# A change to a kernel

A Trainium2 kernel in Tile for eight cores. Each change is traced through the code before it is run; then its result is given, and at the end why.

## The inputs

From the reference program:

~~~python
D_MODEL = 1024
BATCH = 1
SEQ = 512
DEPTH = 2
GRID_W = 64
CHUNK = 128
EPS = 1e-6
MIX_WIDTH = D_MODEL
RET_HEADS = 8
RET_DH = (MIX_WIDTH // 2) // RET_HEADS
RET_WIDTH = RET_HEADS * RET_DH
ROPE_BASE = 10000.0
NA_HEADS = 8
NA_DH = (MIX_WIDTH // 2) // NA_HEADS
NA_WIDTH = NA_HEADS * NA_DH
NA_WIN_R = 8
NA_WIN_C = 16
NA_QBLK = 16
AB_IN_DIM = 4 * RET_WIDTH + 3 * NA_WIDTH
SSD_INNER = 2 * D_MODEL
SSD_HEADDIM = 64
SSD_HEADS = SSD_INNER // SSD_HEADDIM
SSD_GROUPS = 4
SSD_HPG = SSD_HEADS // SSD_GROUPS
SSD_STATE = 128
SSD_CONV = 5
SSD_XBC = SSD_INNER + 2 * SSD_GROUPS * SSD_STATE
SSD_IN_DIM = SSD_INNER + SSD_XBC + 2 * SSD_HEADS
FFN_DIM = 2816
FFN_CONV = 3
N_EVEN = (DEPTH + 1) // 2
N_ODD = DEPTH // 2
kernel_name = 'hybrid_retention_natten_ssd_encoder'
~~~

The reference program's inputs, by name, type and shape, before any split over the cores:

~~~text
x: bfloat16 [1, 512, 1024]
norm_mix_pre: bfloat16 [2, 1024]
norm_mix_post: bfloat16 [2, 1024]
norm_ffn_pre: bfloat16 [2, 1024]
norm_ffn_post: bfloat16 [2, 1024]
ab_w_in: bfloat16 [1, 1024, 3584]
ab_ret_decay_logit: bfloat16 [1, 2, 8]
ab_ret_gn_g: bfloat16 [1, 512]
ab_na_rpb: bfloat16 [1, 8, 15, 31]
ab_w_out: bfloat16 [1, 1024, 1024]
c_w_in: bfloat16 [1, 1024, 5184]
c_conv_w: bfloat16 [1, 5, 3072]
c_conv_b: bfloat16 [1, 3072]
c_dt_bias: bfloat16 [1, 2, 32]
c_a_log: bfloat16 [1, 2, 32]
c_d_skip: bfloat16 [1, 32]
c_norm_g: bfloat16 [1, 2048]
c_w_out: bfloat16 [1, 2048, 1024]
ffn_w_up: bfloat16 [2, 1024, 5632]
ffn_conv_w: bfloat16 [2, 3, 5632]
ffn_conv_b: bfloat16 [2, 5632]
ffn_w_down: bfloat16 [2, 2816, 1024]
~~~

## The kernel

This version passes the check below. Parts that the changes do not touch are left out, as marked.

~~~python
import math
import numpy as np
import ml_dtypes
import concourse.bass as bass
from concourse import mybir
BF = mybir.dt.bfloat16
F32 = mybir.dt.float32
AF = mybir.ActivationFunctionType
ALU = mybir.AluOpType
AX = mybir.AxisListType
G = [list(range(8))]
ALL = ("core_a", "core_b", "hbm")
EPS = 1e-6
S = 512
D = 1024
FT = [(0, 128), (128, 128), (256, 96)]
NEG = -1e30
def input_shard_spec():
    return {
        "ab_ret_decay_logit": (None, None, ALL),
        "ab_ret_gn_g": (None, ALL),
        "ab_na_rpb": (None, ALL, None, None),
        "c_dt_bias": (None, None, ALL),
        "c_a_log": (None, None, ALL),
        "c_d_skip": (None, ALL),
        "c_norm_g": (None, ALL),
        "c_w_out": (None, ALL, None),
        "ffn_w_down": (None, ALL, None),
    }
# ... lines 30 to 37 stand in the diff
    cos, sin = np.cos(ang), np.sin(ang)
    c["rope"] = np.stack([np.concatenate([cos, cos], 0), np.concatenate([-sin, sin], 0)], 1).astype(bf)
# ... lines 40 to 48 stand in the diff
            sel[qcp, qr, 16 * qr + 15 - qcp] = 8.0
    c["nasel"] = sel.astype(bf)
    valid = np.zeros((128, 3, 8, 32), np.float32)
    for pat, b in enumerate((0, 1, 3)):
        c0 = 16 * b
        k0 = min(max(c0 - 8, 0), 32)
        for qc in range(16):
            qa = c0 + qc
            cs = min(max(qa - 8, 0), 48)
# ... lines 58 to 74 stand in the diff
    nc = tc.nc
    pid = nc.partition_id()
    grp = pid // 2
    out = outs[0]
    V, A, P, T, SY = nc.vector, nc.scalar, nc.gpsimd, nc.tensor, nc.sync
    cst = {k: nc.inline_tensor(v, name="k_" + k) for k, v in _consts().items()}
    def bc(ap, n):
        return ap.unsqueeze(len(ap.shape)).broadcast_to(list(ap.shape) + [n])
    from contextlib import ExitStack
    with ExitStack() as es:
# ... lines 85 to 87 left out
        def sb(shape, dt, name, tag=None, bufs=1):
            if tag is None:
                return pool_[0].tile(shape, dt, name=name)
            return wp.tile(shape, dt, name=name, tag=tag, bufs=bufs)
        def mm(shape=None, dt=F32):
            return pp.tile(shape or [128, 512], dt, name="mm", tag="mm", bufs=5)
        def aux(shape=None, dt=F32):
            return pp.tile(shape or [128, 512], dt, name="aux", tag="aux", bufs=3)
        evn = [0]
        def evac(o, i):
            evn[0] += 1
            if evn[0] % 2:
                A.copy(o, i)
            else:
                V.tensor_copy(o, i)
        m0es = ExitStack()
        m0 = m0es.enter_context(tc.sbuf_pool(name="m0", bufs=1))
        def sm0(shape, dt, name):
            return m0.tile(shape, dt, name=name)
# ... lines 107 to 118 stand in the diff
        wV = sm0([128, 8, 2, 64], BF, "wV")
# ... lines 120 to 162 stand in the diff
            for h in range(2):
                for kk in range(2):
                    SY.dma_start(out=wu[l][:, 4 * kk:4 * kk + 4, h],
# ... lines 166 to 217 stand in the diff
            T.transpose(gp[:, k], r3[:, 128 * k:128 * k + 128], ident[0:8, 0:8])
        V.tensor_copy(gt[:], gp[:])
        ssx = sm0([128, 4], F32, "ssx")
        rx = sm0([128, 4], F32, "rx")
        sqj = sm0([128, D], BF, "sqj")
        hn = xn
        hT = sm0([128, 8, S], BF, "hT")
        for t in range(4):
            A.activation(out=sqj[:], in_=xn[:, t], func=AF.Square, accum_out=ssx[:, t:t + 1])
            rstd_of(rx[:, t:t + 1], ssx[:, t:t + 1], 1.0 / D)
            V.tensor_scalar(out=hn[:, t], in0=xn[:, t], scalar1=rx[:, t:t + 1], scalar2=None, op0=ALU.mult)
# ... lines 229 to 239 stand in the diff
            T.transpose(xp[:, k], xo[:, 128 * k:128 * k + 128], ident[0:64, 0:64])
        V.tensor_copy(xres[:], xp[:])
        dlf = sm0([128, 4], F32, "dlf")
        V.tensor_copy(dlf[:, 0:2], dl[:])
        V.scalar_tensor_tensor(out=dlf[:, 2:4], in0=dlf[:, 0:2], scalar=-1.0, in1=dlf[:, 0:2], op0=ALU.mult, op1=ALU.min)
        A.activation(out=dlf[:, 2:4], in_=dlf[:, 2:4], func=AF.Exp)
        A.activation(out=dlf[:, 2:4], in_=dlf[:, 2:4], func=AF.Ln, bias=1.0)
        lg = sm0([128, 2], F32, "lg")
        V.scalar_tensor_tensor(out=lg[:], in0=dlf[:, 0:2], scalar=0.0, in1=dlf[:, 2:4], op0=ALU.min, op1=ALU.subtract)
        V.tensor_scalar(out=lg[:, 1:2], in0=lg[:, 1:2], scalar1=-1.0, scalar2=None, op0=ALU.mult)
        dm1 = sm0([128, 896], F32, "dm1")
        V.tensor_scalar(out=dm1[:], in0=dist[:], scalar1=lg[:, 0:1], scalar2=None, op0=ALU.mult)
        V.scalar_tensor_tensor(out=dm1[:], in0=dist[:], scalar=lg[:, 1:2], in1=dm1[:], op0=ALU.mult, op1=ALU.min)
        dmat = sm0([128, 896], F32, "dmat")
        ln8 = sm0([128, 1], F32, "ln8")
        P.memset(ln8[:], -math.log(8.0))
        A.activation(out=dmat[:], in_=dm1[:], func=AF.Exp, bias=ln8[:])
        nab = sm0([128, 3, 256], BF, "nab")
        for pat, w0 in enumerate((0, -8, -16)):
# ... lines 259 to 266 stand in the diff
                T.matmul(ps[:], w[:, k].rearrange("p a b -> p (a b)"), hT[:, k], start=k == 0, stop=k == 7)
        aT = sm0([128, S], BF, "aT")
        bT = sm0([128, S], BF, "bT")
        A.copy(aT[0:64], pA[0:64])
# ... lines 271 to 273 left out
        gs = sm0([128, 4, 64], F32, "gs")
        pV = mm([128, 4, 128])
        for t in range(4):
            for k in range(8):
# ... lines 278 to 287 stand in the diff
        pN = mm()
        for k in range(8):
            T.matmul(pN[0:64], wN[:, k], hT[:, k], start=k == 0, stop=k == 7)
        nvw = sm0([64, 4, 8, 32], BF, "nvw")
        for b in range(4):
            evac(nvw[:, b], pN[0:64].rearrange("p (r c) -> p r c", c=64)[:, :, K0[b]:K0[b] + 32])
        pW = mm([128, 8, 64], BF)
        for w in range(8):
            T.transpose(pW[:, w], nvw[:, w // 2, 4 * (w % 2):4 * (w % 2) + 4].rearrange("p a b -> p (a b)"), ident[0:64, 0:64])
        A.copy(vw[:], pW[:])
# ... lines 298 to 304 stand in the diff
            V.tensor_tensor(out=s1[:], in0=sw[:], in1=rope[:, 1], op=ALU.mult)
            o = sm0([64, S], BF, "rot" + nm)
            V.tensor_tensor(out=o[:], in0=c1[:], in1=s1[:], op=ALU.add)
            qk.append(o)
        qr_, kr_ = qk
        yT = sb([128, S], BF, "yT")
        wt = sm0([128, 4, S], BF, "wt")
        for l in range(4):
            ps = mm()
            T.matmul(ps[:], kr_[:, 128 * l:128 * l + 128], qr_[:], start=True, stop=True)
            V.tensor_tensor(out=wt[:, l], in0=ps[:], in1=dmat[:, 384 - 128 * l:896 - 128 * l], op=ALU.mult)
# ... lines 316 to 320 left out
        V.tensor_reduce(out=mu[:], in_=pY[:], axis=AX.X, op=ALU.add)
        V.tensor_scalar(out=mu[:], in0=mu[:], scalar1=1.0 / 64, scalar2=None, op0=ALU.mult)
        yc = sm0([128, 4, 64], F32, "yc")
        V.tensor_tensor(out=yc[:], in0=pY[:], in1=bc(mu[:], 64), op=ALU.subtract)
        sq = sm0([128, 4, 64], F32, "sq")
        V.tensor_tensor(out=sq[:], in0=yc[:], in1=yc[:], op=ALU.mult)
        var = sm0([128, 4], F32, "var")
        V.tensor_reduce(out=var[:], in_=sq[:], axis=AX.X, op=ALU.add)
        rstd_of(var[:], var[:], 1.0 / 64)
        V.tensor_tensor(out=yc[:], in0=yc[:], in1=gs[:], op=ALU.mult)
        yr = sm0([128, 4, 64], BF, "yr")
# ... lines 332 to 338 stand in the diff
        pr = sm0([128, 4, 256], BF, "pr")
        for hb in range(2):
            ps = mm([128, 2, 256])
# ... lines 342 to 348 stand in the diff
                b = 2 * hb + i
                A.activation(out=pr[:, b], in_=ps[:, i], func=AF.Exp, scale=0.125, bias=mx[:, b:b + 1], accum_out=sm[:, b:b + 1])
# ... lines 351 to 357 stand in the diff
        pO = mm([128, 4, 64])
        for b in range(4):
            for hf in range(2):
                T.matmul(pO[:, b], prT[:, 2 * b + hf], vw[:, 2 * b + hf], start=hf == 0, stop=hf == 1)
        V.reciprocal(sm[:], sm[:])
# ... lines 363 to 370 stand in the diff
            for hf in range(2):
                src = sb([128, 8, 4, 64], BF, f"s{idx}{hf}", f"s{hf}", 1)
                dst = sb([128, 8, 4, 64], BF, f"d{idx}{hf}", f"d{hf}", 1)
                for d in range(4):
                    dt = 4 * hf + d
                    ps = mm()
                    for n, (lf, r) in enumerate(kparts):
                        T.matmul(ps[:], lf(dt), r, start=n == 0, stop=n == len(kparts) - 1)
                    evac(src[:, :, d], ps[:].rearrange("p (s t) -> p s t", s=8))
                with tc.collective(replica_groups=G, shared_outs=[dst[:]], sems=1, stream=f"a{hf}") as cc:
                    (rs,) = cc.sems
                    inc = cc.remote_dma_broadcast_einops(dst[:].rearrange("p r d t -> p r (d t)"), src[:].rearrange("p r d t -> p r (d t)"), remote_sem=rs, rearrange="R p S f -> S p R f")
                    cc.wait_inc(rs, inc, acquire=[dst[:]])
                recvs.append(dst)
            mg = sb([128, 8, 64], F32, f"mg{idx}", "mg", 2)
            sqb = sb([128, 8, 64], BF, f"sqb{idx}", "sqb", 2)
            pss = aux([128, 64])
# ... lines 388 to 440 stand in the diff
            P.memset(us[:, :, S + 1:S + 2], 0.0)
            act = sb([128, 3, S], BF, f"act{l}", "act", 1)
            gl = sb([128, 3, S], BF, f"gl{l}", "gl", 1)
            for i, (o, n) in enumerate(FT):
                for h in range(2):
# ... lines 446 to 466 stand in the diff
        cp = aux([128, 4, 8], BF)
        for i in range(4):
            T.transpose(cp[:, i], r2[:, 128 * i:128 * i + 128], ident[0:8, 0:8])
        V.tensor_copy(ct[:], cp[:])
# ... lines 471 to 477 stand in the diff
        V.tensor_copy(spf[:, 0:2], sp[:, 0:2])
        V.tensor_copy(spf[:, 2, 0:4], sp[:, 2, 0:4])
        nA = sb([128, 8], F32, "nA")
# ... lines 481 to 494 stand in the diff
        for i in range(4):
# ... lines 496 to 502 stand in the diff
        cT_ = sb([128, S], BF, "cTs")
        for i, o in ((2, bT_), (3, cT_)):
            ps = mm()
            for tap in range(5):
                T.matmul(ps[:], dgc[:, i, tap], us[:, i, tap:tap + S], start=tap == 0, stop=tap == 4)
            A.activation(out=o[:], in_=ps[:], func=AF.Silu, bias=ct[:, i, 5:6])
        for t in range(4):
            ps = mm([128, 384])
            for i in range(3):
                for tap in range(5):
                    T.matmul(ps[:, 128 * i:128 * i + 128], us[:, i, 128 * t + tap:128 * t + tap + 128], dgc[:, i, tap], start=tap == 0, stop=False)
# ... lines 514 to 519 stand in the diff
        A.activation(out=dt_[:], in_=dt_[:], func=AF.Ln, bias=1.0)
        V.scalar_tensor_tensor(out=dt_[:], in0=dtr[:], scalar=0.0, in1=dt_[:], op0=ALU.max, op1=ALU.add)
        la = sb([128, 4, 8], F32, "la")
        V.scalar_tensor_tensor(out=la[:], in0=dt_[:], scalar=-1.0, in1=nA[:].unsqueeze(1).broadcast_to([128, 4, 8]), op0=ALU.mult, op1=ALU.mult)
        pcs = aux([128, 2, 4, 8])
        T.matmul(pcs[:, 0].rearrange("p a b -> p (a b)"), tri[:], la[:].rearrange("p a b -> p (a b)"), start=True, stop=True)
        T.matmul(pcs[:, 1].rearrange("p a b -> p (a b)"), ones32[:], la[:].rearrange("p a b -> p (a b)"), start=True, stop=True)
# ... lines 527 to 530 left out
        V.tensor_tensor(out=cs[:, :, 4:8], in0=pcs[:, 0, :, 4:8], in1=la[:, :, 4:8], op=ALU.subtract)
        ea = sb([128, 2, 4, 8], F32, "ea")
        V.tensor_copy(ea[:, 0], cs[:])
        V.tensor_tensor(out=ea[:, 1], in0=tot[:], in1=cs[:], op=ALU.subtract)
        A.activation(out=ea[:], in_=ea[:], func=AF.Exp)
        et = sb([128, 4, 8], F32, "et")
        A.activation(out=et[:], in_=tot[:], func=AF.Exp)
        nb = sb([128, 4, 8], F32, "nb")
        V.tensor_scalar(out=nb[:, :, 0:4], in0=cs[:, :, 0:4], scalar1=-1.0, scalar2=None, op0=ALU.mult)
        V.tensor_copy(nb[:, :, 4:8], cs[:, :, 4:8])
# ... lines 541 to 553 stand in the diff
            T.matmul(ps[:, 128 * t:128 * t + 128], bT_[:, 128 * t:128 * t + 128], cT_[:, 128 * t:128 * t + 128], start=True, stop=True)
        A.copy(qks[:], ps[:])
        wf = sb([128, 8, S], BF, "wf")
# ... lines 557 to 565 stand in the diff
        xv = xs[:].rearrange("p t (h d) -> p t h d", h=4)
        vs = sb([128, 5, 4, 256], BF, "vs")
        tl = sb([128, 4, 8], F32, "tl")
        V.tensor_tensor(out=tl[:, :, 0:4], in0=dt_[:, :, 0:4], in1=ea[:, 1, :, 0:4], op=ALU.mult)
        V.tensor_tensor(out=tl[:, :, 4:8], in0=dt_[:, :, 4:8], in1=ea[:, 0, :, 4:8], op=ALU.mult)
        for n, sc in enumerate((dt_[:, :, 0:4], dt_[:, :, 4:8], tl[:, :, 0:4], tl[:, :, 4:8])):
            e = V if n % 2 == 0 else P
            for t in range(4):
                e.tensor_tensor(out=vs[:, n, t].rearrange("p (h d) -> p h d", h=4), in0=xv[:, t], in1=bc(sc[:, t], 64), op=ALU.mult)
        for t in range(4):
            P.tensor_tensor(out=vs[:, 4, t].rearrange("p (h d) -> p h d", h=4), in0=xv[:, t], in1=bc(spf[:, 2, 0:4], 64), op=ALU.mult)
# ... lines 577 to 580 left out
        def state(dst, dstb, c, prev, src, vi, hcol):
            p_ = aux([128, 256])
# ... lines 583 to 585 left out
            else:
                V.tensor_tensor(out=dst[:, c].rearrange("p (h d) -> p h d", h=4), in0=dst[:, prev].rearrange("p (h d) -> p h d", h=4), in1=bc(et[:, src, hcol:hcol + 4], 64), op=ALU.mult)
                V.tensor_tensor(out=dst[:, c], in0=p_[:], in1=dst[:, c], op=ALU.add)
            P.tensor_copy(dstb[:, c], dst[:, c])
# ... lines 590 to 595 left out
        ys = sb([128, 4, 256], F32, "ys")
# ... lines 597 to 600 left out
        for t in range(4):
            tt = slice(128 * t, 128 * t + 128)
            py = mm([128, 256])
            for h in range(4):
# ... lines 605 to 611 stand in the diff
                    continue
                pi = aux([128, 256])
                T.matmul(pi[:], cT_[:, tt], hs[:, t], start=True, stop=True)
                V.tensor_tensor(out=yt[:, t].rearrange("p (h d) -> p h d", h=4), in0=pi[:].rearrange("p (h d) -> p h d", h=4), in1=bc(e0, 64), op=ALU.mult)
                V.tensor_tensor(out=yt[:, t], in0=cur[:] if cur is py else cur, in1=yt[:, t], op=ALU.add)
# ... lines 617 to 622 stand in the diff
            inc = cc.remote_dma_broadcast_einops(sse[:], ssy[:], remote_sem=rs, repeat="R p f -> S p R f")
            cc.wait_inc(rs, inc, acquire=[sse[:]])
        rg_ = sb([128, 4], F32, "rg_")
        ssp = sb([128, 2, 4], F32, "ssp")
        V.tensor_copy(ssp[:], sse[:, bass.ds(grp * 2, 2), :])
        V.tensor_tensor(out=rg_[:], in0=ssp[:, 0], in1=ssp[:, 1], op=ALU.add)
        rstd_of(rg_[:], rg_[:], 1.0 / 512)
        yn = sb([128, 4, 256], BF, "yn")
        for t in range(4):
            V.tensor_scalar(out=yn[:, t], in0=ys[:, t], scalar1=rg_[:, t:t + 1], scalar2=None, op0=ALU.mult)
        yT2 = wp.tile([128, 2, S], BF, name="yT2")
# ... lines 634 to 646 stand in the diff
            ps = mm([64, 4, 128])
            for d in range(4):
                T.transpose(ps[:, d], xres[:, 4 * hf + d], ident32[:])
            evac(fo[:, 512 * hf:512 * hf + 512], ps[:].rearrange("p a b -> p (a b)"))
        fe = sb([64, 8, D], BF, "fe")
        with tc.collective(replica_groups=G, shared_outs=[fe[:]], sems=1, stream="o") as cc:
            (rs,) = cc.sems
# ... lines 654 to 656 stand in the diff
~~~

## The check

Each version is built for the chip and then run in the instruction-level simulator with its race detector on. The run must end, and the outputs must be finite and agree with the reference within bounds. A version can fail by a data race, a semaphore race, a deadlock, NaN or inf, wrong values, a read of memory that it has not written, or a refusal by the build. The simulator fills memory that was never written with NaN and refuses most reads of bytes that still belong to an earlier tile. Tile gives a tile its slot at its first write; tiles of one tag take their slots in the order in which the code first writes them, while other ready work may be reordered; a deadlock over slots is found when the kernel is built.

## Change 1, to the kernel above

~~~diff
--- before.py
+++ after.py
@@ -30,8 +30,6 @@
 def _consts():
     c = {}
     bf = ml_dtypes.bfloat16
-    c["ident"] = np.eye(128, dtype=np.float32).astype(bf)
-    c["ident32"] = np.eye(128, dtype=np.float32)
     half = 32
     inv = 1.0 / (10000.0 ** (np.arange(half, dtype=np.float32) / half))
     ang = np.arange(S, dtype=np.float32)[None, :] * inv[:, None].astype(np.float32)
@@ -40,9 +38,6 @@
     perm = np.zeros((64, 64), np.float32)
     for i in range(64):
         perm[(i + 32) % 64, i] = 1.0
-    c["perm"] = perm.astype(bf)
-    p = np.arange(128)[:, None]
-    c["dist"] = (np.arange(896)[None, :] - 384 - p).astype(np.float32)
     sel = np.zeros((16, 8, 128), np.float32)
     for qr in range(8):
         for qcp in range(16):
@@ -58,17 +53,15 @@
             for kc in range(32):
                 if cs <= k0 + kc < cs + 16:
                     valid[qc::16, pat, :, kc] = 1.0
-    c["navalid"] = valid.reshape(128, 3, 256).astype(bf)
-    c["naneg"] = ((1.0 - valid) * NEG).reshape(128, 3, 256).astype(bf)
-    i = np.arange(128)
-    c["tri"] = (i[:, None] <= i[None, :]).astype(np.float32)
-    mf = np.where(i[:, None] <= i[None, :], 0.0, NEG)
-    mb = np.where(i[:, None] > i[None, :], 0.0, NEG)
-    c["smask"] = np.stack([np.tile(mf, (1, 4)), np.tile(mb, (1, 4))], 1).astype(bf)
-    s1 = np.zeros((24, 8, 128), np.float32)
+    pk = np.zeros((128, 288), np.float32)
+    pk[:, 0:128] = np.eye(128)
+    pk[0:64, 128:192] = perm
+    pk[:, 192:288] = ((1.0 - valid[:, :, 0]) * NEG).reshape(128, 96)
+    c["pack"] = pk.astype(bf)
+    s1 = np.zeros((96, 8, 128), np.float32)
     for r in range(8):
         for q in range(3):
-            s1[q * 8 + r, r, :] = 1.0 if r < 4 else -1.0
+            s1[q * 32 + r, r, :] = 1.0 if r < 4 else -1.0
     c["ssel"] = s1.astype(bf)
     return c
 def kernel(tc, ins, outs):
@@ -107,12 +100,17 @@
         def const(name, dt=BF, f=None):
             t = (f or sb)(list(cst[name].shape), dt, "c_" + name)
             return t
+        pack = const("pack")
+        ident = pack[:, 0:128]
+        perm = pack[0:64, 128:192]
+        SY.dma_start(out=pack[:], in_=cst["pack"][:])
         x = ins["x"]
         xn = sm0([128, 4, D], BF, "xn")
         for t in range(4):
             SY.dma_start(out=xn[:, t], in_=x[0, 128 * t:128 * t + 128, :])
-        ident = const("ident")
-        A.dma_start(out=ident[:], in_=cst["ident"][:])
+        r3 = sm0([8, D], BF, "r3")
+        for n, nm in enumerate(("norm_mix_pre", "norm_mix_post", "norm_ffn_pre", "norm_ffn_post")):
+            SY.dma_start(out=r3[2 * n:2 * n + 2, :], in_=ins[nm][:, :])
         w_in = ins["ab_w_in"]
         wA = sm0([128, 8, 2, 64], BF, "wA")
         wB = sm0([128, 8, 2, 64], BF, "wB")
@@ -120,43 +118,41 @@
         wN = sm0([128, 8, 64], BF, "wN")
         def wsec(s):
             return w_in[0].rearrange("(k p) (s c) -> p k s c", p=128, s=7)[:, :, s, :][:, :, bass.ds(pid * 64, 64)]
-        r3 = sm0([8, D], BF, "r3")
-        for n, nm in enumerate(("norm_mix_pre", "norm_mix_post", "norm_ffn_pre", "norm_ffn_post")):
-            A.dma_start(out=r3[2 * n:2 * n + 2, :], in_=ins[nm][:, :])
-        for dst, s in ((wA[:, :, 0], 0), (wA[:, :, 1], 4), (wB[:, :, 0], 1), (wB[:, :, 1], 5),
-                       (wV[:, :, 0], 2), (wN[:], 6), (wV[:, :, 1], 3)):
-            SY.dma_start(out=dst, in_=wsec(s))
+        def lw(dst, sec):
+            SY.dma_start(out=dst, in_=wsec(sec))
+        lw(wA[:, :, 0], 0)
+        lw(wA[:, :, 1], 4)
+        rope = const("rope", f=sm0)
+        SY.dma_start(out=rope[:], in_=cst["rope"][:])
+        lw(wB[:, :, 0], 1)
+        lw(wB[:, :, 1], 5)
         dl = sm0([128, 2], BF, "dl")
-        A.dma_start(out=dl[:], in_=ins["ab_ret_decay_logit"][0, :, :].rearrange("a b -> b a").broadcast_to([128, 2]))
-        rope = const("rope", f=sm0)
-        A.dma_start(out=rope[:], in_=cst["rope"][:])
-        perm = const("perm", f=sm0)
-        A.dma_start(out=perm[:], in_=cst["perm"][:])
-        dist = const("dist", F32, sm0)
-        A.dma_start(out=dist[:], in_=cst["dist"][:])
+        SY.dma_start(out=dl[:], in_=ins["ab_ret_decay_logit"][0, :, :].rearrange("a b -> b a").broadcast_to([128, 2]))
+        zr = sm0([1, 48], BF, "zr")
+        P.memset(zr[:], 0.0)
+        scr = nc.dram_tensor("rpb_pad", [1, 512], BF)
+        SY.dma_start(out=scr[:, 0:16], in_=zr[:, 0:16])
+        SY.dma_start(out=scr[:, 481:512], in_=zr[:, 0:31])
+        SY.dma_start(out=scr[:, 16:481], in_=ins["ab_na_rpb"][0, :, :, :].rearrange("a b c -> a (b c)"))
+        lw(wV[:, :, 0], 2)
+        lw(wN[:], 6)
+        lw(wV[:, :, 1], 3)
+        t2 = sm0([16, 15, 48], BF, "t2")
+        sa = scr[:, :]
+        SY.dma_start(out=t2[:], in_=bass.AP(tensor=sa.tensor, offset=sa.offset, ap=[[1, 16], [31, 15], [1, 48]]))
         nasel = const("nasel", f=sm0)
-        A.dma_start(out=nasel[:], in_=cst["nasel"][:])
-        navalid = const("navalid", f=sm0)
-        A.dma_start(out=navalid[:], in_=cst["navalid"][:])
-        naneg = const("naneg", f=sm0)
-        A.dma_start(out=naneg[:], in_=cst["naneg"][:])
-        t2 = sm0([16, 15, 48], BF, "t2")
-        P.memset(t2[:], 0.0)
-        for q in range(16):
-            (SY if q % 2 else A).dma_start(out=t2[q:q + 1, :, 16 - q:47 - q], in_=ins["ab_na_rpb"][0, :, :, :])
+        SY.dma_start(out=nasel[:], in_=cst["nasel"][:])
         gng = sm0([128, 64], BF, "gng")
-        A.dma_start(out=gng[:], in_=ins["ab_ret_gn_g"][0:1, :].broadcast_to([128, 64]))
-        xo = sm0([64, D], BF, "xo")
-        A.dma_start(out=xo[:], in_=x[0, bass.ds(pid * 64, 64), :])
+        SY.dma_start(out=gng[:], in_=ins["ab_ret_gn_g"][0:1, :].broadcast_to([128, 64]))
+        r1 = sb([8, 2, 352], BF, "r1")
+        for l in range(2):
+            SY.dma_start(out=r1[4 * l:4 * l + 3], in_=ins["ffn_conv_w"][l].rearrange("t (h c) -> t h c", h=2)[:, :, bass.ds(pid * 352, 352)])
+            SY.dma_start(out=r1[4 * l + 3:4 * l + 4], in_=ins["ffn_conv_b"][l:l + 1].rearrange("t (h c) -> t h c", h=2)[:, :, bass.ds(pid * 352, 352)])
         wo0 = sb([128, D], BF, "wo0")
         SY.dma_start(out=wo0[0:64, :], in_=ins["ab_w_out"][0, bass.ds(pid * 64, 64), :])
         SY.dma_start(out=wo0[64:128, :], in_=ins["ab_w_out"][0, bass.ds(pid * 64 + 512, 64), :])
-        r1 = sb([16, 352], BF, "r1")
-        for l in range(2):
-            for h in range(2):
-                o = 8 * l + 4 * h
-                A.dma_start(out=r1[o:o + 3, :], in_=ins["ffn_conv_w"][l, :, bass.ds(pid * 352 + 2816 * h, 352)])
-                A.dma_start(out=r1[o + 3:o + 4, :], in_=ins["ffn_conv_b"][l:l + 1, bass.ds(pid * 352 + 2816 * h, 352)])
+        xo = sm0([64, D], BF, "xo")
+        SY.dma_start(out=xo[:], in_=x[0, bass.ds(pid * 64, 64), :])
         wu = [sb([128, 8, 2, 352], BF, f"wu{l}") for l in range(2)]
         wd = [sb([128, 3, D], BF, f"wd{l}") for l in range(2)]
         def load_ffn(l):
@@ -166,52 +162,55 @@
                                  in_=ins["ffn_w_up"][l].rearrange("(k p) c -> p k c", p=128)[:, 4 * kk:4 * kk + 4, bass.ds(pid * 352 + 2816 * h, 352)])
             SY.dma_start(out=wd[l][:, 0:2, :], in_=ins["ffn_w_down"][l, 0:256, :].rearrange("(k p) c -> p k c", p=128))
             SY.dma_start(out=wd[l][0:96, 2, :], in_=ins["ffn_w_down"][l, 256:352, :])
+        r2 = sb([8, 512], BF, "r2")
+        P.memset(r2[:], 0.0)
+        crow = sb([1, 512], BF, "crow")
+        for lo, n, src in ((0, 256, pid * 256), (256, 128, grp * 128 + 2048), (384, 128, grp * 128 + 2560)):
+            SY.dma_start(out=r2[0:5, lo:lo + n], in_=ins["c_conv_w"][0, :, bass.ds(src, n)])
+            SY.dma_start(out=r2[5:6, lo:lo + n], in_=ins["c_conv_b"][0:1, bass.ds(src, n)])
+            SY.dma_start(out=crow[:, lo:lo + n], in_=ins["c_conv_b"][0:1, bass.ds(src, n)])
+        SY.dma_start(out=r2[6:7, 0:256], in_=ins["c_norm_g"][0:1, :])
         load_ffn(0)
         cw = ins["c_w_in"][0].rearrange("(k p) c -> p k c", p=128)
         wz = sb([128, 8, 264], BF, "wz")
         wx = sb([128, 8, 512], BF, "wx")
+        SY.dma_start(out=wz[:, :, 0:256], in_=cw[:, :, bass.ds(pid * 256, 256)])
+        SY.dma_start(out=wz[:, :, 256:260], in_=cw[:, :, bass.ds(pid * 4 + 5120, 4)])
+        SY.dma_start(out=wz[:, :, 260:264], in_=cw[:, :, bass.ds(pid * 4 + 5152, 4)])
         SY.dma_start(out=wx[:, :, 0:256], in_=cw[:, :, bass.ds(pid * 256 + 2048, 256)])
         SY.dma_start(out=wx[:, :, 256:384], in_=cw[:, :, bass.ds(grp * 128 + 4096, 128)])
         SY.dma_start(out=wx[:, :, 384:512], in_=cw[:, :, bass.ds(grp * 128 + 4608, 128)])
-        SY.dma_start(out=wz[:, :, 0:256], in_=cw[:, :, bass.ds(pid * 256, 256)])
-        SY.dma_start(out=wz[:, :, 256:260], in_=cw[:, :, bass.ds(pid * 4 + 5120, 4)])
-        SY.dma_start(out=wz[:, :, 260:264], in_=cw[:, :, bass.ds(pid * 4 + 5152, 4)])
+        sp = sb([128, 3, 8], BF, "sp")
+        for d in range(2):
+            SY.dma_start(out=sp[:, 0, 4 * d:4 * d + 4], in_=ins["c_dt_bias"][0, d:d + 1, :].broadcast_to([128, 4]))
+            SY.dma_start(out=sp[:, 1, 4 * d:4 * d + 4], in_=ins["c_a_log"][0, d:d + 1, :].broadcast_to([128, 4]))
+        SY.dma_start(out=sp[:, 2, 0:4], in_=ins["c_d_skip"][0:1, :].broadcast_to([128, 4]))
+        ssel = const("ssel")
+        SY.dma_start(out=ssel[:], in_=cst["ssel"][:])
         wo1 = sb([128, 2, D], BF, "wo1")
         SY.dma_start(out=wo1[:], in_=ins["c_w_out"][0].rearrange("(k p) c -> p k c", p=128))
-        r2 = sb([8, 512], BF, "r2")
-        P.memset(r2[:], 0.0)
-        crow = sb([1, 512], BF, "crow")
-        for lo, n, src in ((0, 256, pid * 256), (256, 128, grp * 128 + 2048), (384, 128, grp * 128 + 2560)):
-            A.dma_start(out=r2[0:5, lo:lo + n], in_=ins["c_conv_w"][0, :, bass.ds(src, n)])
-            A.dma_start(out=r2[5:6, lo:lo + n], in_=ins["c_conv_b"][0:1, bass.ds(src, n)])
-            A.dma_start(out=crow[:, lo:lo + n], in_=ins["c_conv_b"][0:1, bass.ds(src, n)])
-        A.dma_start(out=r2[6:7, 0:256], in_=ins["c_norm_g"][0:1, :])
-        sp = sb([128, 3, 8], BF, "sp")
-        for d in range(2):
-            A.dma_start(out=sp[:, 0, 4 * d:4 * d + 4], in_=ins["c_dt_bias"][0, d:d + 1, :].broadcast_to([128, 4]))
-            A.dma_start(out=sp[:, 1, 4 * d:4 * d + 4], in_=ins["c_a_log"][0, d:d + 1, :].broadcast_to([128, 4]))
-        A.dma_start(out=sp[:, 2, 0:4], in_=ins["c_d_skip"][0:1, :].broadcast_to([128, 4]))
-        ident32 = const("ident32", F32)
-        A.dma_start(out=ident32[:], in_=cst["ident32"][:])
-        tri = const("tri", F32)
-        A.dma_start(out=tri[:], in_=cst["tri"][:])
-        smask = const("smask")
-        A.dma_start(out=smask[:], in_=cst["smask"][:])
-        ssel = const("ssel")
-        A.dma_start(out=ssel[:], in_=cst["ssel"][:])
         load_ffn(1)
+        dist = sm0([128, 896], F32, "dist")
+        P.iota(dist[:], [[1, 896]], base=-384, channel_multiplier=-1, allow_small_or_imprecise_dtypes=True)
         ones = sb([128, 128], BF, "ones")
         P.memset(ones[:], 1.0)
         ones32 = sb([128, 128], F32, "ones32")
         P.memset(ones32[:], 1.0)
-        mh = sb([128, 64], F32, "mh")
-        P.memset(mh[:], -0.5)
+        epst = sb([128, 1], F32, "epst")
+        P.memset(epst[:], EPS)
+        actd = sb([1, 8], F32, "actd")
+        ident32 = sb([128, 128], F32, "ident32")
+        V.tensor_copy(ident32[:], ident)
+        tri = sb([128, 128], F32, "tri")
+        P.memset(tri[:], 1.0)
+        P.affine_select(out=tri[:], in_=tri[:], pattern=[[1, 128]], compare_op=ALU.is_ge, fill=0.0, base=0, channel_multiplier=-1)
+        smask = sb([128, 2, S], BF, "smask")
+        P.memset(smask[:], 0.0)
+        P.affine_select(out=smask[:, 0], in_=smask[:, 0], pattern=[[0, 4], [1, 128]], compare_op=ALU.is_ge, fill=NEG, base=0, channel_multiplier=-1)
+        P.affine_select(out=smask[:, 1], in_=smask[:, 1], pattern=[[0, 4], [-1, 128]], compare_op=ALU.is_gt, fill=NEG, base=0, channel_multiplier=1)
         def rstd_of(o, ss, scale):
-            V.tensor_scalar(out=o, in0=ss, scalar1=scale, scalar2=EPS, op0=ALU.mult, op1=ALU.add)
-            n = 1
-            for d in o.shape[1:]:
-                n *= d
-            P.tensor_tensor(out=o, in0=o, in1=mh[0:o.shape[0], 0:n], op=ALU.pow)
+            A.activation(out=o, in_=ss, func=AF.Ln, scale=scale, bias=epst[0:o.shape[0]])
+            A.activation(out=o, in_=o, func=AF.Exp, scale=-0.5)
         gt = sb([128, 8, 8], F32, "gt")
         gp = aux([128, 8, 8], BF)
         for k in range(8):
@@ -229,11 +228,12 @@
         for k in range(8):
             tp = mm([128, S], BF)
             for t in range(4):
-                T.transpose(tp[:, 128 * t:128 * t + 128], hn[:, t, 128 * k:128 * k + 128], ident[:])
+                T.transpose(tp[:, 128 * t:128 * t + 128], hn[:, t, 128 * k:128 * k + 128], ident)
             if k % 2:
                 V.tensor_scalar(out=hT[:, k], in0=tp[:], scalar1=gt[:, k, 0:1], scalar2=None, op0=ALU.mult)
             else:
                 A.activation(out=hT[:, k], in_=tp[:], func=AF.Copy, scale=gt[:, k, 0:1])
+        _dump(nc,'hT',hT[:])
         xres = sb([128, 8, 64], F32, "xres")
         xp = aux([128, 8, 64], BF)
         for k in range(8):
@@ -259,8 +259,8 @@
             bp = aux([128, 256])
             for qr in range(8):
                 T.matmul(bp[:].rearrange("p (a b) -> p a b", a=8), nasel[:, qr], t2[:, 7 - qr:15 - qr, 16 + w0:48 + w0], start=qr == 0, stop=qr == 7)
-            V.tensor_tensor(out=nab[:, pat], in0=bp[:], in1=navalid[:, pat], op=ALU.mult)
-        V.tensor_tensor(out=nab[:], in0=nab[:], in1=naneg[:], op=ALU.add)
+            V.tensor_tensor(out=nab[:, pat].rearrange("p (a b) -> p a b", a=8), in0=bp[:].rearrange("p (a b) -> p a b", a=8),
+                            in1=pack[:, 192 + 32 * pat:224 + 32 * pat].unsqueeze(1).broadcast_to([128, 8, 32]), op=ALU.add)
         pA, pB = mm(), mm()
         for ps, w in ((pA, wA), (pB, wB)):
             for k in range(8):
@@ -278,10 +278,12 @@
                 T.matmul(pV[:, t], hT[:, k, 128 * t:128 * t + 128], wV[:, k].rearrange("p a b -> p (a b)"), start=k == 0, stop=k == 7)
         V.tensor_copy(rv[:], pV[:, :, 0:64])
         th = sm0([128, 4, 64], F32, "th")
-        A.activation(out=th[:], in_=pV[:, :, 64:128], func=AF.Tanh, scale=0.5)
-        V.scalar_tensor_tensor(out=th[:], in0=th[:], scalar=1.0, in1=pV[:, :, 64:128], op0=ALU.add, op1=ALU.mult)
+        A.activation(out=th[:], in_=pV[:, :, 64:128], func=AF.Exp, scale=-1.0)
+        V.tensor_scalar(out=th[:], in0=th[:], scalar1=1.0, scalar2=None, op0=ALU.add)
+        V.reciprocal(th[:], th[:])
+        V.tensor_tensor(out=th[:], in0=th[:], in1=pV[:, :, 64:128], op=ALU.mult)
         gh = sm0([128, 64], F32, "gh")
-        V.tensor_scalar(out=gh[:], in0=gng[:], scalar1=0.5, scalar2=None, op0=ALU.mult)
+        V.tensor_copy(gh[:], gng[:])
         P.tensor_tensor(out=gs[:], in0=th[:], in1=gh[:].unsqueeze(1).broadcast_to([128, 4, 64]), op=ALU.mult)
         K0 = [0, 8, 24, 32]
         vw = sm0([128, 8, 64], BF, "vw")
@@ -298,7 +300,7 @@
         qk = []
         for nm, src in (("q", aT), ("k", bT)):
             sw = aux([64, S])
-            T.matmul(sw[:], perm[:], src[0:64, :], start=True, stop=True)
+            T.matmul(sw[:], perm, src[0:64, :], start=True, stop=True)
             c1 = sm0([64, S], BF, "rc" + nm)
             V.tensor_tensor(out=c1[:], in0=src[0:64, :], in1=rope[:, 0], op=ALU.mult)
             s1 = sm0([64, S], BF, "rs" + nm)
@@ -332,7 +334,7 @@
         V.tensor_tensor(out=yr[:], in0=yc[:], in1=bc(var[:], 64), op=ALU.mult)
         pT = mm([128, S], BF)
         for j in range(4):
-            T.transpose(pT[0:64, 128 * j:128 * j + 128], yr[:, j], ident[:])
+            T.transpose(pT[0:64, 128 * j:128 * j + 128], yr[:, j], ident)
         bv = bT[:].rearrange("p (r c) -> p r c", c=64)
         mx = sm0([128, 4], F32, "mx")
         sm = sm0([128, 4], F32, "sm")
@@ -342,7 +344,7 @@
             for i in range(2):
                 b = 2 * hb + i
                 T.matmul(ps[:, i].rearrange("p (a b) -> p a b", a=8), aT[64:128, 128 * b:128 * b + 128], bv[64:128, :, K0[b]:K0[b] + 32], start=True, stop=False)
-                T.matmul(ps[:, i], ident[:], nab[:, (0, 1, 1, 2)[b]], start=False, stop=True)
+                T.matmul(ps[:, i], ident, nab[:, (0, 1, 1, 2)[b]], start=False, stop=True)
             V.tensor_reduce(out=mx[:, 2 * hb:2 * hb + 2], in_=ps[:], axis=AX.X, op=ALU.max)
             V.tensor_scalar(out=mx[:, 2 * hb:2 * hb + 2], in0=mx[:, 2 * hb:2 * hb + 2], scalar1=-0.125, scalar2=None, op0=ALU.mult)
             for i in range(2):
@@ -351,7 +353,7 @@
         pTs = mm([128, 8, 128], BF)
         for b in range(4):
             for hf in range(2):
-                T.transpose(pTs[:, 2 * b + hf], pr[:, b, 128 * hf:128 * hf + 128], ident[:])
+                T.transpose(pTs[:, 2 * b + hf], pr[:, b, 128 * hf:128 * hf + 128], ident)
         prT = sm0([128, 8, 128], BF, "prT")
         V.tensor_copy(prT[:, 0:4], pTs[:, 0:4])
         A.copy(prT[:, 4:8], pTs[:, 4:8])
@@ -363,8 +365,9 @@
         no = sm0([128, 4, 64], BF, "no")
         V.tensor_tensor(out=no[:], in0=pO[:], in1=bc(sm[:], 64), op=ALU.mult)
         for b in range(4):
-            T.transpose(pT[64:128, :].rearrange("p (r c) -> p r c", c=64)[:, :, 16 * b:16 * b + 16], no[:, b], ident[:])
+            T.transpose(pT[64:128, :].rearrange("p (r c) -> p r c", c=64)[:, :, 16 * b:16 * b + 16], no[:, b], ident)
         A.copy(yT[:], pT[:])
+        _dump(nc,'yT',yT[:])
         m0es.close()
         def boundary(idx, kparts, gpost, final=False):
             recvs = []
@@ -388,53 +391,68 @@
             for hf in range(2):
                 ps = mm([128, 4, 64])
                 for r in range(8):
-                    T.matmul(ps[:].rearrange("p a b -> p (a b)"), ident[:], recvs[hf][:, r].rearrange("p a b -> p (a b)"), start=r == 0, stop=r == 7)
+                    T.matmul(ps[:].rearrange("p a b -> p (a b)"), ident, recvs[hf][:, r].rearrange("p a b -> p (a b)"), start=r == 0, stop=r == 7)
                 A.activation(out=sqb[:, 4 * hf:4 * hf + 4], in_=ps[:], func=AF.Square)
                 V.tensor_tensor(out=mg[:, 4 * hf:4 * hf + 4], in0=ps[:], in1=bc(gt[:, 4 * hf:4 * hf + 4, gpost], 64), op=ALU.mult)
             for k in range(8):
                 T.matmul(pss[:], ones[:], sqb[:, k], start=k == 0, stop=k == 7)
             rm = sb([128, 64], F32, f"rm{idx}", "rm", 2)
             rstd_of(rm[:], pss[:], 1.0 / D)
-            V.tensor_tensor(out=mg[:], in0=mg[:], in1=rm[:].unsqueeze(1).broadcast_to([128, 8, 64]), op=ALU.mult)
-            V.tensor_tensor(out=xres[:], in0=xres[:], in1=mg[:], op=ALU.add)
-            if final:
-                return None
-            sq2 = sb([128, 8, 64], BF, f"sq2{idx}", "sq2", 2)
-            A.activation(out=sq2[:], in_=xres[:], func=AF.Square)
-            ps2 = aux([128, 64])
-            for k in range(8):
-                T.matmul(ps2[:], ones[:], sq2[:, k], start=k == 0, stop=k == 7)
-            r2_ = sb([128, 64], F32, f"rn{idx}", "rn", 2)
-            rstd_of(r2_[:], ps2[:], 1.0 / D)
             evs = []
+            hs = []
             for hf in range(2):
+                hh = slice(4 * hf, 4 * hf + 4)
+                V.tensor_tensor(out=mg[:, hh], in0=mg[:, hh], in1=rm[:].unsqueeze(1).broadcast_to([128, 4, 64]), op=ALU.mult)
+                if final:
+                    V.tensor_tensor(out=xres[:, hh], in0=xres[:, hh], in1=mg[:, hh], op=ALU.add)
+                    continue
                 h = sb([128, 4, 64], BF, f"h{idx}{hf}", f"h{hf}", 2)
-                V.tensor_tensor(out=h[:], in0=xres[:, 4 * hf:4 * hf + 4], in1=r2_[:].unsqueeze(1).broadcast_to([128, 4, 64]), op=ALU.mult)
+                V.tensor_tensor(out=h[:], in0=xres[:, hh], in1=mg[:, hh], op=ALU.add)
+                hs.append(h)
                 ev = sb([128, 4, 8, 64], BF, f"e{idx}{hf}", f"e{hf}", 1)
                 with tc.collective(replica_groups=G, shared_outs=[ev[:]], sems=1, stream=f"g{hf}") as cc:
                     (rs,) = cc.sems
                     inc = cc.remote_dma_broadcast_einops(ev[:], h[:], remote_sem=rs, repeat="R p d t -> S p d R t")
                     cc.wait_inc(rs, inc, acquire=[ev[:]])
                 evs.append(ev)
-            return evs
+            if final:
+                return None
+            V.tensor_tensor(out=xres[:], in0=xres[:], in1=mg[:], op=ALU.add)
+            sq2 = sb([128, 8, 64], BF, f"sq2{idx}", "sq2", 2)
+            ps2 = aux([128, 64])
+            for hf in range(2):
+                A.activation(out=sq2[:, 4 * hf:4 * hf + 4], in_=hs[hf][:], func=AF.Square)
+                for k in range(4):
+                    T.matmul(ps2[:], ones[:], sq2[:, 4 * hf + k], start=hf + k == 0, stop=hf + k == 4)
+            r2_ = sb([128, 64], F32, f"rn{idx}", "rn", 2)
+            rstd_of(r2_[:], ps2[:], 1.0 / D)
+            rb = sb([128, 8, 64], F32, f"rb{idx}", "rb", 2)
+            with tc.collective(replica_groups=G, shared_outs=[rb[:]], sems=1, stream="rs") as cc:
+                (rs,) = cc.sems
+                inc = cc.remote_dma_broadcast_einops(rb[:], r2_[:], remote_sem=rs, repeat="R p t -> S p R t")
+                cc.wait_inc(rs, inc, acquire=[rb[:]])
+            return evs, rb[:].rearrange("p r t -> p (r t)")
         def hk(evs, k):
             return evs[k // 4][:, k % 4].rearrange("p r t -> p (r t)")
-        ft1 = sb([128, 3, 16], F32, "ft1")
-        fp = aux([128, 3, 16], BF)
+        ft1 = sb([128, 2, 3, 8], F32, "ft1")
+        fp = aux([128, 2, 3, 8], BF)
+        for h in range(2):
+            for i, (o, n) in enumerate(FT):
+                T.transpose(fp[0:n, h, i], r1[:, h, o:o + n], ident[0:8, 0:8])
         for i, (o, n) in enumerate(FT):
-            T.transpose(fp[0:n, i], r1[:, o:o + n], ident[0:16, 0:16])
-            V.tensor_copy(ft1[0:n, i], fp[0:n, i])
+            V.tensor_copy(ft1[0:n, :, i], fp[0:n, :, i])
         dg = sb([128, 2, 2, 3, 3, 128], BF, "dg")
-        for l in range(2):
+        def ffn_diag(l):
             for h in range(2):
                 for i, (o, n) in enumerate(FT):
                     for tap in range(3):
-                        c = 8 * l + 4 * h + tap
-                        P.tensor_scalar(out=dg[0:n, l, h, i, tap, 0:n], in0=ident[0:n, 0:n], scalar1=ft1[0:n, i, c:c + 1], scalar2=1.0, op0=ALU.mult, op1=ALU.mult)
+                        c = 4 * l + tap
+                        P.tensor_scalar(out=dg[0:n, l, h, i, tap, 0:n], in0=ident[0:n, 0:n], scalar1=ft1[0:n, h, i, c:c + 1], scalar2=1.0, op0=ALU.mult, op1=ALU.mult)
+        ffn_diag(0)
         def scale_w(w, gcol):
             for k in range(8):
                 V.tensor_scalar(out=w[:, k], in0=w[:, k], scalar1=gt[:, k, gcol:gcol + 1], scalar2=None, op0=ALU.mult)
-        def ffn(l, evs, final):
+        def ffn(l, evs, rb, final):
             w = wu[l]
             us = sb([128, 6, S + 2], BF, f"us{l}", "us", 1)
             P.memset(us[:, :, 0:1], 0.0)
@@ -446,21 +464,25 @@
                     ps = mm()
                     for k in range(8):
                         T.matmul(ps[0:n], w[:, k, h, o:o + n], hk(evs, k), start=k == 0, stop=k == 7)
-                    evac(us[0:n, 2 * i + h, 1:S + 1], ps[0:n])
+                    V.tensor_tensor(out=us[0:n, 2 * i + h, 1:S + 1], in0=ps[0:n], in1=rb[0:n], op=ALU.mult)
                 for h in range(2):
                     pc = mm()
                     for tap in range(3):
                         T.matmul(pc[0:n], dg[0:n, l, h, i, tap, 0:n], us[0:n, 2 * i + h, tap:tap + S], start=tap == 0, stop=tap == 2)
-                    c = 8 * l + 4 * h + 3
+                    c = 4 * l + 3
                     if h == 0:
-                        A.activation(out=gl[0:n, i], in_=pc[0:n], func=AF.Gelu_apprx_tanh, bias=ft1[0:n, i, c:c + 1])
+                        A.activation(out=gl[0:n, i], in_=pc[0:n], func=AF.Gelu_apprx_tanh, bias=ft1[0:n, h, i, c:c + 1])
                     else:
-                        V.scalar_tensor_tensor(out=act[0:n, i], in0=pc[0:n], scalar=ft1[0:n, i, c:c + 1], in1=gl[0:n, i], op0=ALU.add, op1=ALU.mult)
+                        V.scalar_tensor_tensor(out=act[0:n, i], in0=pc[0:n], scalar=ft1[0:n, h, i, c:c + 1], in1=gl[0:n, i], op0=ALU.add, op1=ALU.mult)
+            A.activation(out=actd[:, 0:1], in_=gl[0:1, 2, 0:1], func=AF.Ln, scale=0.0, bias=1.0)
             parts = [(lambda dt, i=i, n=n: wd[l][0:n, i, 128 * dt:128 * dt + 128], act[0:n, i]) for i, (o, n) in enumerate(FT)]
             return boundary(2 * l + 1, parts, 6 + l, final)
         scale_w(wu[0][:].rearrange("p k a b -> p k (a b)"), 4)
-        evs = boundary(0, [(lambda dt: wo0[:, 128 * dt:128 * dt + 128], yT[:])], 2)
-        evs = ffn(0, evs, False)
+        evs, rb = boundary(0, [(lambda dt: wo0[:, 128 * dt:128 * dt + 128], yT[:])], 2)
+        _dump(nc,'x0',xres[:])
+        A.activation(out=actd[:, 1:2], in_=rb[0:1, 0:1], func=AF.Gelu_apprx_tanh, scale=0.0)
+        evs, rb = ffn(0, evs, rb, False)
+        _dump(nc,'x1',xres[:])
         scale_w(wx, 1)
         scale_w(wz, 1)
         ct = sb([128, 4, 8], F32, "ct")
@@ -471,7 +493,7 @@
         dgc = sb([128, 4, 5, 128], BF, "dgc")
         for i in range(4):
             for tap in range(5):
-                P.tensor_scalar(out=dgc[:, i, tap], in0=ident[:], scalar1=ct[:, i, tap:tap + 1], scalar2=1.0, op0=ALU.mult, op1=ALU.mult)
+                P.tensor_scalar(out=dgc[:, i, tap], in0=ident, scalar1=ct[:, i, tap:tap + 1], scalar2=1.0, op0=ALU.mult, op1=ALU.mult)
         for k in range(2):
             V.tensor_scalar(out=wo1[:, k], in0=wo1[:, k], scalar1=ct[:, k, 6:7], scalar2=None, op0=ALU.mult)
         spf = sb([128, 3, 8], F32, "spf")
@@ -481,14 +503,19 @@
         A.activation(out=nA[:], in_=spf[:, 1], func=AF.Exp)
         m1es = ExitStack()
         pool_[0] = m1es.enter_context(tc.sbuf_pool(name="m1", bufs=1, reuse_waits="tile"))
+        prn = aux([128, 4])
+        rn = sb([128, 4], F32, "rnn")
+        for t in range(4):
+            T.matmul(prn[:, t:t + 1], rb[0:1, 128 * t:128 * t + 128], ones32[0:1, 0:1], start=True, stop=True)
+        V.tensor_copy(rn[:], prn[:])
         zs = sb([128, 4, 256], BF, "zs")
         dtr = sb([128, 4, 8], F32, "dtr")
         for t in range(4):
             ps = mm()
             for k in range(8):
                 T.matmul(ps[:, 0:264], hk(evs, k)[:, 128 * t:128 * t + 128], wz[:, k], start=k == 0, stop=k == 7)
-            A.activation(out=zs[:, t], in_=ps[:, 0:256], func=AF.Silu)
-            V.tensor_tensor(out=dtr[:, t], in0=ps[:, 256:264], in1=spf[:, 0], op=ALU.add)
+            A.activation(out=zs[:, t], in_=ps[:, 0:256], func=AF.Silu, scale=rn[:, t:t + 1])
+            V.scalar_tensor_tensor(out=dtr[:, t], in0=ps[:, 256:264], scalar=rn[:, t:t + 1], in1=spf[:, 0], op0=ALU.mult, op1=ALU.add)
         us = sb([128, 4, S + 4], BF, "usd")
         P.memset(us[:, :, 0:2], 0.0)
         P.memset(us[:, :, S + 2:S + 4], 0.0)
@@ -496,7 +523,7 @@
             ps = mm()
             for k in range(8):
                 T.matmul(ps[:], wx[:, k, 128 * i:128 * i + 128], hk(evs, k), start=k == 0, stop=k == 7)
-            evac(us[:, i, 2:S + 2], ps[:])
+            V.tensor_tensor(out=us[:, i, 2:S + 2], in0=ps[:], in1=rb, op=ALU.mult)
         xs = sb([128, 4, 256], BF, "xs")
         bn = sb([128, 4, 128], BF, "bn")
         bT_ = sb([128, S], BF, "bTs")
@@ -514,6 +541,7 @@
                 T.matmul(ps[:, 128 * i:128 * i + 128], ones[0:1, :], crow[:, 128 * i:128 * i + 128], start=False, stop=True)
             A.activation(out=xs[:, t], in_=ps[:, 0:256], func=AF.Silu)
             A.activation(out=bn[:, t], in_=ps[:, 256:384], func=AF.Silu)
+        _dump(nc,'xs',xs[:])
         dt_ = sb([128, 4, 8], F32, "dt_")
         V.scalar_tensor_tensor(out=dt_[:], in0=dtr[:], scalar=-1.0, in1=dtr[:], op0=ALU.mult, op1=ALU.min)
         A.activation(out=dt_[:], in_=dt_[:], func=AF.Exp)
@@ -541,13 +569,15 @@
         pr8 = aux([8, S])
         for t in range(4):
             T.transpose(pr8[:, 128 * t:128 * t + 128], cs[:, t], ident32[:])
-        rr = sb([8, 3, S], BF, "rr")
+        rr = sb([96, S], BF, "rr")
+        P.memset(rr[:], 0.0)
         rf = sb([8, S], F32, "rf")
-        V.tensor_copy(rr[:, 0], pr8[:])
-        V.tensor_tensor(out=rf[:], in0=pr8[:], in1=rr[:, 0], op=ALU.subtract)
-        V.tensor_copy(rr[:, 1], rf[:])
-        V.tensor_tensor(out=rf[:], in0=rf[:], in1=rr[:, 1], op=ALU.subtract)
-        V.tensor_copy(rr[:, 2], rf[:])
+        V.tensor_copy(rr[0:8], pr8[:])
+        V.tensor_tensor(out=rf[:], in0=pr8[:], in1=rr[0:8], op=ALU.subtract)
+        rh = sb([8, S], BF, "rh")
+        V.tensor_copy(rh[:], rf[:])
+        V.tensor_copy(rr[32:40], rh[:])
+        V.tensor_tensor(out=rr[64:72], in0=rf[:], in1=rh[:], op=ALU.subtract)
         qks = sb([128, S], BF, "qks")
         ps = mm()
         for t in range(4):
@@ -557,9 +587,8 @@
         gg = sb([128, 8, S], BF, "gg")
         for r in range(8):
             pg = mm()
-            for q in range(3):
-                T.matmul(pg[:], ssel[0:8, r], rr[:, q], start=q == 0, stop=False)
-            T.matmul(pg[:], ident[:], smask[:, 0 if r < 4 else 1], start=False, stop=True)
+            T.matmul(pg[:], ssel[:, r], rr[:], start=True, stop=False)
+            T.matmul(pg[:], ident, smask[:, 0 if r < 4 else 1], start=False, stop=True)
             for t in range(4):
                 A.activation(out=gg[:, r, 128 * t:128 * t + 128], in_=pg[:, 128 * t:128 * t + 128], func=AF.Exp, bias=nb[:, t, r:r + 1])
             V.tensor_tensor(out=wf[:, r], in0=gg[:, r], in1=qks[:], op=ALU.mult)
@@ -605,7 +634,7 @@
                 hh = slice(64 * h, 64 * h + 64)
                 T.matmul(py[:, hh], wf[:, h, tt], vs[:, 0, t, hh], start=True, stop=False)
                 T.matmul(py[:, hh], wf[:, 4 + h, tt], vs[:, 1, t, hh], start=False, stop=False)
-                T.matmul(py[:, hh], ident[:], vs[:, 4, t, hh], start=False, stop=True)
+                T.matmul(py[:, hh], ident, vs[:, 4, t, hh], start=False, stop=True)
             cur = py
             for hs, has, e0, yt in ((hfb, t > 0, ea[:, 0, t, 0:4], yt1), (hbb, t < 3, ea[:, 1, t, 4:8], yt2)):
                 if not has:
@@ -617,6 +646,7 @@
                 cur = yt[:, t]
             V.tensor_tensor(out=ys[:, t], in0=cur, in1=zs[:, t], op=ALU.mult)
             A.activation(out=ysq[:, t], in_=ys[:, t], func=AF.Square, accum_out=ssy[:, t:t + 1])
+        _dump(nc,'ys',ys[:])
         sse = sb([128, 8, 4], F32, "sse")
         with tc.collective(replica_groups=G, shared_outs=[sse[:]], sems=1, stream="n") as cc:
             (rs,) = cc.sems
@@ -634,13 +664,15 @@
         for c in range(2):
             tp = mm([128, S], BF)
             for t in range(4):
-                T.transpose(tp[:, 128 * t:128 * t + 128], yn[:, t, 128 * c:128 * c + 128], ident[:])
+                T.transpose(tp[:, 128 * t:128 * t + 128], yn[:, t, 128 * c:128 * c + 128], ident)
             evac(yT2[:, c], tp[:])
         pool_[0] = wp
         m1es.close()
         scale_w(wu[1][:].rearrange("p k a b -> p k (a b)"), 5)
-        evs = boundary(2, [(lambda dt, c=c: wo1[:, c, 128 * dt:128 * dt + 128], yT2[:, c]) for c in range(2)], 3)
-        ffn(1, evs, True)
+        evs, rb = boundary(2, [(lambda dt, c=c: wo1[:, c, 128 * dt:128 * dt + 128], yT2[:, c]) for c in range(2)], 3)
+        _dump(nc,'x2',xres[:])
+        A.activation(out=actd[:, 2:3], in_=rb[0:1, 0:1], func=AF.Gelu_apprx_tanh, scale=0.0)
+        ffn(1, evs, rb, True)
         pool_[0] = es.enter_context(tc.sbuf_pool(name="m2", bufs=1, reuse_waits="tile"))
         fo = sb([64, D], BF, "fo")
         for hf in range(2):
@@ -654,3 +686,6 @@
             inc = cc.remote_dma_broadcast_einops(fe[:], fo[:], remote_sem=rs, repeat="R p f -> S p R f")
             cc.wait_inc(rs, inc, acquire=[fe[:]])
         SY.dma_start(out=out[0].rearrange("(r p) d -> p r d", p=64), in_=fe[:])
+def _dump(nc,name,ap):
+    t=nc.dram_tensor("dbg_"+name,list(ap.shape),ap.dtype,kind="ExternalOutput")
+    nc.sync.dma_start(out=t[:],in_=ap)
~~~

### Trace

1. Hunks in order.
- `_consts`: seven constants go; `pack` [128,288] holds eye, perm and the column mask; `ssel` grows to 96 rows.
- Load section: loads move to SY. `r1` becomes [8,2,352], and `t2` is read from a DRAM scratch `rpb_pad`.
- Generated constants: `dist`, `tri`, `smask` and `ident32` are built on chip, with new `epst` and `actd`. `rstd_of` becomes Ln then Exp.
- `nab` adds the mask from `pack`. `th` becomes an exp-based sigmoid.
- `boundary` sends unnormalised `h`, then `r2_` into `rb` [128,8,64] (tag `rb`, bufs 2, stream "rs").
- FFN: `ft1` is [128,2,3,8]; the `dg` build becomes `def ffn_diag(l)`; `us` is multiplied by `rb`.
- SSD: `prn`/`rn` scales, `rr` [96,S].
- `_dump` writes seven debug outputs.

2. Scratch geometry. The source offset of `t2[p,a,j]` is p+31a+j. The last is 15+434+47=496, below 512. The three writes cover 0:16, 16:481 and 481:512, so every byte read has a writer. With rpb at 16+31a+c, column j equals 16-p+c, the same placement as the removed loop. Outside c=0..30 the value is now a neighbouring row's bias instead of 0. Does that reach a valid cell? Valid cells have c=kc-qc+15 within 0..30, and the others receive -1e30 through `pack[:, 192+32*pat:...]`. The geometry holds.

3. Scratch ordering. Is the read of `scr` ordered after the three SY writes? The Trainium skill says two DMAs through one engine are not ordered, so queue order is not enough; a semaphore wait is needed. `scr` comes from `nc.dram_tensor`, not a pool, and the read uses a hand-made `bass.AP` on the same `sa.tensor`. Whether a wait is emitted for such a tensor is not shown by any printed line. This remains a possible race, not a certain one.

4. Mask equivalence. `valid` is assigned over all eight rows at once (`valid[qc::16, pat, :, kc] = 1.0`), so `valid[:, :, 0]` carries everything. `pack` columns are 128+64+96=288, and pat=2 ends at 288. Good.

5. Generated constants. `dist`: base -384, multiplier -1, giving j-384-p, the old formula. `tri` keeps 1 where j-p>=0. `smask[:,0]` keeps 0 where p<=j, and `smask[:,1]` keeps 0 where p-j>0, matching mf and mb. The pattern [[0,4],[1,128]] counts 512 elements, as the operand has. All are memset before the select.

6. `rstd_of`: exp(-0.5·ln(scale·ss+eps)); `epst` is memset first. Its bias slice starts at partition 0, like `o`. `th`: x/(1+exp(-x)) with `gh` unhalved equals the old 0.5·x·(1+tanh(x/2)). The `V.tensor_tensor` has one PSUM input. Both close.

7. `boundary` flags. `start=hf + k == 0` is true only at (0,0). `stop=hf + k == 4`: hf=0 reaches 3, and hf=1,k=3 gives 4, once. `sq2` halves are written before they are read. The `hs` entries are filled for both halves when not final, and final returns before use. `h` = xres+mg is computed before `xres` is updated in place, so nothing is added twice.

8. `rb`: `r2_` is identical on all partitions because it comes from an all-ones matmul. Gathered per rank, rb[p, 64R+t] is the scale of token 64R+t, matching `hk`. Trips idx 0, 1, 2 take slots 0, 1, 0; the last reader of idx 0 is `ffn(0)`, before idx 2 is written. `prn[:, t]` = rb row 0 times 1 turns the row into a column. The shapes are legal.

9. `rr`: the P memset covers 96 rows, then rows 0:8, 32:40 and 64:72 take the three limbs. `ssel` rows 32q+r pick exactly those. Every start is a quadrant start, and the two SBUF inputs `rf` and `rh` both begin at partition 0. Closed by `P.memset(rr[:], 0.0)`.

10. `r1` rows: l=0 uses 0..2 and 3, l=1 uses 4..6 and 7. The transposes give `fp[0:n,h,i]` eight columns; taps are c=4l+tap and the bias 4l+3. `ft1[0:n, :, i]` is written for all three i. Correct.

11. `dg`, shape [128,2,2,3,3,128], with the second axis being l. Who writes each half? Before, `for l in range(2):` wrote both. Now the body sits in `def ffn_diag(l):` and the calls must be counted. The diff adds one: `ffn_diag(0)`, right after the definition. The remaining added lines, through `scale_w(wu[1]...)`, the second `boundary` and `ffn(1, evs, rb, True)`, contain no `ffn_diag(1)`. Omitted lines are unchanged ones and cannot call a name that this diff introduces.
   - First trip, l=0, h=0, i=0, tap=0: the P `tensor_scalar` writes dg[0:128,0,0,0,0,0:128]. The last trip writes dg[0:96,0,1,2,2,0:96]. Nothing has second index 1.

12. Reader. `ffn(1, ...)` runs `T.matmul(pc[0:n], dg[0:n, l, h, i, tap, 0:n], us[...])` with l=1. Its first trip loads dg[0:128,1,0,0,0,0:128] as the stationary operand: bytes of the tile that no instruction wrote. There is no memset of `dg`. `dg` holds its slot from the l=0 writes, so the read lands in 4608 bytes per partition (2·3·3·128·2) that are either NaN fill or left by another tile. Dependency tracking has no writer to wait for. This happens on every schedule; if the read were let through, NaN would pass through `pc`, `act` and the final boundary into `fo`.

13. Remaining places. `actd` columns are written before any use, and nothing reads them. `gl[0:1, 2, 0:1]` is written by the i=2 trip. `_dump` reads `hT`, `yT`, `xres`, `xs` and `ys` after their writes, under distinct output names; `hT` and `yT` are dumped before `m0es.close()`. These add traffic only. The dumps look like debugging left in a version that otherwise aims at the right result.

14. Weighing. The certain fault is the unwritten half `dg[:, 1]`, read by the second FFN's convolution. The scratch ordering of step 3 would be met earlier if nothing orders it, but it is only possible. NaN is the same fault seen downstream. The forecast is failure by a read of never-written memory.

Verdict before the run: it reads memory that it has not written, or goes out of bounds (chance of passing: 3 in 100).

### Result

The version read memory that it had not written, or went out of bounds.

~~~text
concourse.bass_interp.WorkerFailure: Worker process crashed during simulation: 1 (exit code 1), 3 (exit code 1), 4 (exit code 1), 6 (exit code 1), 7 (exit code 1)
Worker 1 raised RuntimeError: Attempt to read data for sbuf tensor dg_585 (id: 80) accessed memory that's uninitialized
(The other workers' errors are in this exception's `raised`, and on stderr.)
~~~

## Trying a fix

Steps 11 and 12 found this fault. The tile `dg_585` of Worker 1 is `dg`; its uninitialized bytes are `dg[:, 1]`, read when `ffn(1, evs, rb, True)` runs. The new `def ffn_diag(l):` is called only as `ffn_diag(0)`, so a call with 1 is needed before that reader.

~~~diff
--- before.py
+++ after.py
@@ -484,4 +484,5 @@
         evs, rb = ffn(0, evs, rb, False)
         _dump(nc,'x1',xres[:])
+        ffn_diag(1)
         scale_w(wx, 1)
         scale_w(wz, 1)
~~~

The call adds 18 Pool writes that fill every slice `dg[0:n, 1, h, i, tap, 0:n]` the second FFN reads, with taps from columns 4 to 6 of `ft1`. It allocates no tile, so no space or slot count changes. The crash may have hidden a fault in the second FFN, the final output or the debug dumps, and a race on `scr` stays possible. A pass is likely. Chance of passing: 84 in 100.

The patched version passed the check.

The unwritten bytes of `dg` were not only `dg[:, 1]`: in the i=2 blocks rows and columns 96 to 127 have no writer in any version, but nothing reads them. The run confirms that the missing call was the fault and that no second fault hid behind it in the check, whose race detector reported nothing on `scr`; the patched version was not run on a chip. The patch cures the fault and gives up no part of the change: the layer 1 build stays apart from `ffn_diag(0)`. A call directly after `ffn_diag(0)` would also supply the writes.

## Why change 1 failed

The rule comes from the check's statement: a version can fail by a read of memory that it has not written, as this matmul's read of `dg` did. A tile's slot may be held through writes to one part of it while another part has no writer. Before the change, `for l in range(2):` around the build wrote, for both layers, every slice of `dg` that is read.

A chip would be harmed too: by the code the second FFN's convolution would use whatever those SBUF bytes hold (not run).

The trace in hindsight. Steps 11 and 12 decided it: counting the calls of `ffn_diag` and following l=1 to the matmul. Step 1 is false: "seven constants go". Eight go: `ident`, `ident32`, `perm`, `dist`, `navalid`, `naneg`, `tri`, `smask`. Step 2's `c=kc-qc+15` holds only for absolute columns; with the code's block-local `kc` and `qc` the offset `w0` must be added. Its sentence on the values outside c=0..30 is too broad: left of c=0 in row a=0 and right of c=30 in row a=14 the read meets the zero padding of `scr`, so the value there is still 0. The step's conclusion stands. Step 3's doubt about the order of the `scr` writes and the `t2` read did not show in the run: the patched version leaves those lines as they were and passed with the race detector on. Step 11 spoke of left-out lines, but only to say that unchanged lines cannot call a name that the diff introduces.

To carry over. When a change turns a loop that filled a tile into a function called per index, count the calls and match every index that a later read uses to a call before it.
